# A change to a kernel

A Trainium2 kernel in Tile. Each change is traced through the code before it is run; then its result is given, and at the end why.

## The inputs

From the reference program:

~~~python
D_MODEL = 1024
BATCH = 1
SEQ = 512
DEPTH = 2
MEM_LEN = 256
N_MIXERS = 2
N_RET_LAYERS = (DEPTH + 1) // 2
N_CONV_LAYERS = DEPTH // 2
MIX_WIDTH = 2 * D_MODEL
XATTN_HEADS = 4
XATTN_WIDTH = MIX_WIDTH // 4
XATTN_HEAD_DIM = XATTN_WIDTH // XATTN_HEADS
BRANCH_WIDTH = MIX_WIDTH - XATTN_WIDTH
RET_HEADS = 8
RET_QK_DIM = D_MODEL // RET_HEADS
RET_V_DIM = BRANCH_WIDTH // RET_HEADS
CHUNK = 128
CONV_WIDTH = 31
ROPE_BASE = 10000.0
EPS = 1e-6
RET_IN_WIDTH = 2 * D_MODEL + BRANCH_WIDTH + XATTN_WIDTH + MIX_WIDTH
CONV_IN_WIDTH = 2 * BRANCH_WIDTH + XATTN_WIDTH + MIX_WIDTH
kernel_name = "hybrid_retention_conformer_memxattn"
_drawn_inputs = setup_inputs
def setup_inputs(seed: int = 0) -> dict:
    key = jax.random.key(seed)
    ks = jax.random.split(key, 20)
    f32 = jnp.float32
    nrm = lambda k, shape, scale: jax.random.normal(k, shape, f32) * scale
    x = jax.random.normal(ks[0], (BATCH, SEQ, D_MODEL), f32)
    mem = jax.random.normal(ks[1], (BATCH, MEM_LEN, D_MODEL), f32)
    offset = jax.random.randint(ks[2], (BATCH, 1), 0, 1024, dtype=jnp.int32)
    positions = offset + jnp.arange(SEQ, dtype=jnp.int32)[None, :]
    return {
        "x": x,
        "mem": mem,
        "positions": positions,
        "mem_norm_g": 1.0 + nrm(ks[3], (D_MODEL,), 0.02),
        "w_mem_kv": nrm(ks[4], (D_MODEL, 2 * XATTN_WIDTH), D_MODEL ** -0.5),
        "norm_pre_g": 1.0 + nrm(ks[5], (DEPTH, D_MODEL), 0.02),
        "norm_post_g": 1.0 + nrm(ks[6], (DEPTH, D_MODEL), 0.02),
        "ret_w_in": nrm(ks[7], (N_RET_LAYERS, D_MODEL, RET_IN_WIDTH), D_MODEL ** -0.5),
        "ret_w_out": nrm(ks[8], (N_RET_LAYERS, MIX_WIDTH, D_MODEL), MIX_WIDTH ** -0.5),
        "conv_w_in": nrm(ks[9], (N_CONV_LAYERS, D_MODEL, CONV_IN_WIDTH), D_MODEL ** -0.5),
        "conv_dw_w": nrm(ks[10], (N_CONV_LAYERS, CONV_WIDTH, BRANCH_WIDTH), CONV_WIDTH ** -0.5),
        "conv_dw_b": nrm(ks[11], (N_CONV_LAYERS, BRANCH_WIDTH), 0.02),
        "conv_ln_g": 1.0 + nrm(ks[12], (N_CONV_LAYERS, BRANCH_WIDTH), 0.02),
        "conv_ln_b": nrm(ks[13], (N_CONV_LAYERS, BRANCH_WIDTH), 0.02),
        "conv_w_out": nrm(ks[14], (N_CONV_LAYERS, MIX_WIDTH, D_MODEL), MIX_WIDTH ** -0.5),
    }
def setup_inputs(seed=0):
    import zlib
    import numpy as np
    out = dict(_drawn_inputs(seed))
    spreads = {}
    factors = {'mem_norm_g': 8.0,
     'norm_post_g': 2.702,
     'conv_ln_g': 27.524,
     'conv_ln_b': 27.15,
     'conv_dw_b': 3.322}
    for name, (base, spread) in spreads.items():
        noise = np.random.default_rng([zlib.crc32(name.encode()), seed]).standard_normal(out[name].shape)
        drawn = base * np.exp(spread * noise) if base else spread * noise
        out[name] = __import__('jax').numpy.asarray(drawn.astype(out[name].dtype))
    for name, factor in factors.items():
        out[name] = (out[name] * factor).astype(out[name].dtype)
    return out
~~~

## The kernel

This version passes the check below. Parts that the changes do not touch are left out, as marked.

~~~python
import math
from contextlib import ExitStack
import numpy as np
import concourse.bass as bass
import concourse.tile as tile
from concourse import mybir
from concourse._compat import with_exitstack
F32 = mybir.dt.float32
F32R = mybir.dt.float32r
I32 = mybir.dt.int32
AF = mybir.ActivationFunctionType
ALU = mybir.AluOpType
# ... lines 13 to 15 left out
P = 128
S = 512
NT = S // P
D = 1024
KD = D // P
M = 256
NH = 8
DK = 128
DV = 192
XH = 4
BW = 1536
NB = BW // P
CW = 31
EPS = 1e-6
SCALE = 1.0 / math.sqrt(128.0)
G = 512
# ... lines 32 to 37 stand in the diff
    return round(v / step) * step
PI1 = _bits(TWO_PI, 2.0**-12)
PI2 = _bits(TWO_PI - PI1, 2.0**-24)
# ... lines 41 to 63 left out
TA = _turns(22)
TB = _turns(12)
@with_exitstack
# ... lines 67 to 73 stand in the diff
    uid = [0]
    def nm(s):
        uid[0] += 1
        return f"{s}_{uid[0]}"
    def mm_ps():
        return ps.tile([P, 512], F32, tag="mm", bufs=4, name=nm("mm"))
    def tp_ps():
        return ps.tile([P, 512], F32, tag="tp", bufs=2, name=nm("tp"))
    def acc_ps():
        return ps.tile([P, 512], F32, tag="acc", bufs=2, name=nm("acc"))
    def big(dt, shape):
        return gp.tile(shape, dt, tag="big", bufs=8, name=nm("big"))
    def w4(shape=(P, D), dt=F32):
        return gp.tile(list(shape), dt, tag="w4", bufs=4, name=nm("w4"))
    def tiny(shape):
        return gp.tile(shape, F32, tag="tiny", bufs=32, name=nm("tiny"))
    ident = gp.tile([P, P], F32, name="ident")
    ones = gp.tile([P, P], F32, name="ones")
# ... lines 92 to 95 left out
    taps = gp.tile([P, NB, CW], F32, name="taps")
    cvec = gp.tile([P, 3, NB], F32, name="cvec")
    x1d = dp.tile([S, D], F32, name="x1d")
    nc.gpsimd.memset(nhalf, -0.5)
    nc.gpsimd.memset(ones, 1.0)
# ... lines 101 to 142 stand in the diff
        nc.tensor.matmul(dst, lh, rh, start=start, stop=False)
        nc.tensor.matmul(dst, lh, rl, start=False, stop=False)
        nc.tensor.matmul(dst, ll, rh, start=False, stop=stop)
    def proj(hT, tok_major, evac, n=S):
        cnt = n // P if tok_major else 4
        acc, unit = [], []
        def chunk(u, a):
            if not acc:
                acc.extend(mm_ps() for _ in range(cnt))
            if a == 0:
                unit[:] = next_unit()
            hi, lo = unit
            for k in range(2):
                kt = 2 * u + k
                hs = hT(kt)
                if tok_major:
                    lhs = tuple(t[:, a * P:(a + 1) * P] for t in hs)
                    split3(acc[a], lhs, (hi[:, k, :], lo[:, k, :]), kt == 0, kt == 7)
                else:
# ... lines 162 to 184 stand in the diff
                                op0=ALU.mult, op1=ALU.add)
        r = tiny([P, width])
        nc.gpsimd.tensor_tensor(out=r, in0=v, in1=nhalf[:, :width], op=ALU.pow)
        return r
    def spread(col, dg, sp):
        for t in range(NT):
            nc.vector.tensor_scalar(out=dg[:, t * P:(t + 1) * P], in0=ident,
                                    scalar1=col[:, t:t + 1], scalar2=None, op0=ALU.mult)
        nc.tensor.matmul(sp, ones, dg, start=True, stop=True)
        return sp
# ... lines 195 to 197 left out
        ss = tiny([P, 1])
        nc.scalar.activation(out=junk, in_=xt, func=AF.Square, accum_out=ss)
        return ss
    def transp(pt, xs, kp, ts_=(0, 1)):
# ... lines 202 to 223 left out
    def make_hT():
        h = [[big(F32R, [P, 4, S]) for _ in range(2)] for _ in range(2)]
        def dst(half):
# ... lines 227 to 230 left out
        return dst, get
    nc.scalar.dma_start(out=ident, in_=c_eye)
    nc.scalar.dma_start(out=gcols, in_=g_cols.rearrange("p (a k) -> p a k", a=3))
    mts = [w4() for _ in range(2)]
    for c in range(2):
# ... lines 236 to 247 stand in the diff
        nc.tensor.matmul(warm[:, :P], ones, ones, start=True, stop=True)
    memT = [big(F32R, [P, KD, M]) for _ in range(2)]
    mget = lambda kt: tuple(m[:, kt, :] for m in memT)
    mem_T = lambda kp: lambda: transpose_split(mts, kp, gcols[:, 0], mget)
    mr = {}
    def mem_rstd():
# ... lines 254 to 259 left out
    def mk_T(a):
        pt = tp_ps()
        for h in range(XH):
            nc.tensor.transpose(pt[:, h * P:(h + 1) * P], kks[a][:, h * P:(h + 1) * P], ident)
        nc.vector.tensor_copy(out=mkT[:, :, a * P:(a + 1) * P],
# ... lines 265 to 283 stand in the diff
            pe = pes[t] = w4([P, XH, M])
            mx = tiny([P, XH])
            sm = tiny([P, XH])
            for hp in range(2):
                sc = tp_ps()
# ... lines 289 to 320 left out
        def av(t):
# ... lines 322 to 326 left out
            tok = slice(t * P, (t + 1) * P)
            g = gx[:, :, tok]
            nc.vector.tensor_tensor(out=g, in0=po.rearrange("p (h n) -> p h n", h=XH), in1=g,
                                    op=ALU.mult)
# ... lines 331 to 342 stand in the diff
        return lambda a, acc: nc.scalar.activation(out=dst[:, a, :], in_=acc, func=AF.Silu)
    def out_proj(yT, layer, res, finish, junk, sides, mids=()):
        gpo = gp.tile([P, D], F32, tag="gb", bufs=1, name=nm("gpo"))
        nc.sync.dma_start(out=gpo, in_=bcast(post_g[layer], D))
        ss = [tiny([P, 2]) for _ in range(NT)]
        hold, acc, w = {}, [], []
        def mms(t, j, w):
            k = j % 2
            split3(acc[t], tuple(y[:, t * P:(t + 1) * P] for y in yT(j)),
                   (w[0][:, k, :], w[1][:, k, :]), j == 0, j == 15)
        def sumsq(t, half):
            nc.scalar.activation(out=junk(), in_=acc[t], func=AF.Square,
                                 accum_out=ss[t][:, half:half + 1])
        def lead(half, u, t):
# ... lines 357 to 360 left out
            for j in (2 * u, 2 * u + 1):
                mms(t, j, w)
            if u == 7:
                if "o0" not in hold:
                    wide = gp.tile([P, 3, NT, G], F32, tag="wide", bufs=1, name=nm("o0"))
                    hold["o0"] = wide[:, 0]
# ... lines 367 to 403 stand in the diff
        zeta = lp.tile([P, NH], F32, name="zeta")
        inv = lp.tile([P, 1], F32, name="inv")
        cosT = lp.tile([P, S], F32, name="cosT")
        sinT = lp.tile([P, S], F32, name="sinT")
# ... lines 408 to 416 left out
        def rope_tables():
# ... lines 418 to 455 left out
            for hf in range(2):
                src = slice(hf * 64, hf * 64 + 64)
# ... lines 458 to 460 left out
                nc.vector.tensor_copy(out=sinT[0:64, tok], in_=sn[src])
                ts(sinT[64:128, tok], sn[src], -1.0, 1.0, ALU.mult, ALU.mult)
        xq, gx = big(F32, [P, XH, S]), None
        yx = None
# ... lines 465 to 473 stand in the diff
        weave(proj(hT, False, evac_silu(gx)))
        yx = [big(F32R, [P, XH, S]) for _ in range(2)]
        xa = xattn(xq, gx, yx)
        weave(proj(hT, True, evac_vb(1)),
# ... lines 478 to 490 left out
        qk, mxs = {}, {}
        def evac_qk(g):
            def evac(a, acc):
# ... lines 494 to 509 stand in the diff
                sc = tp_ps()
                for c in range(NT):
                    cc = slice(c * P, (c + 1) * P)
                    nc.tensor.matmul(sc[:, cc], k[:, cc], q[:, cc], start=True, stop=True)
# ... lines 514 to 559 stand in the diff
                r = tiny([P, NT])
                nc.gpsimd.tensor_tensor(out=r, in0=var, in1=nhalf[:, :NT], op=ALU.pow)
# ... lines 562 to 572 stand in the diff
            def evac(t, acc):
                sg = w2("ra", 2)
                nc.scalar.activation(out=sg, in_=acc, func=AF.Silu)
                vv = vb[:, t, c * G:(c + 1) * G]
                nc.vector.tensor_tensor(out=vv, in0=vv, in1=sg, op=ALU.mult)
            return evac
        ym = {}
        def y_T(ct):
# ... lines 581 to 587 stand in the diff
                                        ident)
                split_y(ym[c], j, pt, nc.vector)
            return go
        weave(proj(hT, True, evac_gate(0)), head_sides(3))
# ... lines 592 to 599 stand in the diff
                nxt["dst"], nxt["get"] = make_hT()
            nc.sync.dma_start(out=x1d[t * P:(t + 1) * P, :], in_=y)
            nxt[t] = normed(y)
        def x1_T(kp):
# ... lines 604 to 610 stand in the diff
            return lp.tile(list(shape), F32, tag=tag, bufs=bufs, name=nm(tag))
        PR = 5
        PAD = CW - 1
        NOFFS = [[0, 0], [8, 8], [9, 9], [9, 9], [9, 9], [9, 9]]
        cy = gp.tile([P, NB, S], F32, tag="wide", bufs=1, name="cy")
        gls = {}
        def evac_ug(g):
            keep = {}
            def evac(a, acc):
                if a % 2 == 0:
                    keep["u"] = acc
                    return
                gl = lp.tile([P, PAD + S], F32, tag="gl", bufs=8, name=nm("gl"))
                nc.gpsimd.memset(gl[:, :PAD], 0.0)
                nc.scalar.activation(out=gl[:, PAD:], in_=acc, func=AF.Sigmoid)
                nc.vector.tensor_tensor(out=gl[:, PAD:], in0=keep["u"], in1=gl[:, PAD:],
# ... lines 627 to 663 stand in the diff
            for kp in range(4):
                transp(late["pt"][kp], [nxt[2], None], kp, (0,))
        def x1_T3():
# ... lines 667 to 793 stand in the diff
    n = g.shape[1] // G
    return g.reshape(k // 256, 2, P, n, G).transpose(3, 0, 2, 1, 4).reshape(n * (k // 256), P, 2 * G)
def _pairs(a, b, n):
    return [c for i in range(2 * n) for base in (a, b) for c in range(base + P * i, base + P * i + P)]
# ... lines 798 to 813 left out
    xi = np.broadcast_to(np.exp((idx[None, None, :] + 1) * GAMMA_LOG[None, :, None]), (P, NH, P))
# ... lines 815 to 845 left out
~~~

## The check

Each version is built for the chip and then run in the instruction-level simulator with its race detector on. The run must end, and the outputs must be finite and agree with the reference within bounds. A version can fail by a data race, a semaphore race, a deadlock, NaN or inf, wrong values, a read of memory that it has not written, or a refusal by the build. The simulator fills memory that was never written with NaN and refuses most reads of bytes that still belong to an earlier tile. Tile gives a tile its slot at its first write; tiles of one tag take their slots in the order in which the code first writes them, while other ready work may be reordered; a deadlock over slots is found when the kernel is built.

## Change 1, to the kernel above

~~~diff
--- before.py
+++ after.py
@@ -32,6 +32,9 @@
 GAMMA_LOG = np.log1p(-np.exp2(-5.0 - np.arange(NH, dtype=np.float64)))
 CHUNK_DECAY = [float(np.exp(P * g)) for g in GAMMA_LOG]
 WARM = 24
+DBG = 1
+RATE = (2.2, 2.2, 2.3, 2.3, 2.3, 2.3, 2.0, 2.0, 2.4, 2.4)
+LN = (6, 12, 14, 0, 3)
 MAGIC = 12582912.0
 TWO_PI = 2.0 * math.pi
 def _bits(v, step):
@@ -67,7 +70,9 @@
 def trunk(ctx, tc, x, mem, pos, g_cols, w_mem, post_g, w0, w1, dw_w, dw_b,
           ln_g, ln_b, c_mask, c_xi, c_zeta, c_inv, c_eye, out):
     nc = tc.nc
-    ctx.enter_context(tc.manual_schedule(engines={mybir.EngineType.PE}))
+    ET = mybir.EngineType
+    ctx.enter_context(tc.manual_schedule(
+        engines={ET.PE, ET.Activation, ET.DVE, ET.Pool, ET.SP}))
     gp = ctx.enter_context(tc.tile_pool(name="gp", bufs=1))
     ps = ctx.enter_context(tc.tile_pool(name="ps", bufs=1, space=PSUM))
     dp = ctx.enter_context(tc.tile_pool(name="dp", bufs=1, space=DRAM))
@@ -101,42 +106,63 @@
     units = [w_mem[i] for i in range(8)]
     units += [w0[i] for i in range(w0.shape[0])]
     units += [w1[i] for i in range(w1.shape[0])]
-    ready = {}
-    state = {"next": 0, "use": 0}
-    AHEAD = 3
-    def load_unit():
-        i = state["next"]
-        state["next"] += 1
-        with tc.high_priority(offset=300 if i >= 6 else 0):
-            raw = gp.tile([P, 2, G], F32, tag="wraw", bufs=3, name=nm("wraw"))
-            nc.sync.dma_start(out=raw, in_=units[i].rearrange("p (k c) -> p k c", k=2))
+    nu = len(units)
+    raws, his, los = {}, {}, {}
+    sent = {"dma": 0, "conv": 0, "use": 0}
+    held = []
+    def send(upto):
+        for i in range(sent["dma"], min(upto, sent["conv"] + 3, nu)):
+            raws[i] = gp.tile([P, 2, G], F32, tag="wraw", bufs=3, name=nm("wraw"))
+            nc.sync.dma_start(out=raws[i], in_=units[i].rearrange("p (k c) -> p k c", k=2))
+            sent["dma"] = i + 1
+    def conv_units(upto):
+        for i in range(sent["conv"], min(upto, nu)):
+            send(i + 1)
             hi = gp.tile([P, 2, G], F32R, tag="whi", bufs=5, name=nm("whi"))
             lo = gp.tile([P, 2, G], F32R, tag="wlo", bufs=5, name=nm("wlo"))
+            raw = raws.pop(i)
             nc.scalar.copy(out=hi, in_=raw)
-            if i < 8 or 56 <= i < 72 or i >= 118:
+            if i < 8 or 56 <= i < 72 or i in (73, 75, 119, 121) or i > 122:
                 nc.vector.tensor_tensor(out=lo, in0=raw, in1=hi.bitcast(F32), op=ALU.subtract)
             else:
-                cut = 256 if 71 < i < 78 else 512
                 for k in range(2):
-                    for c in range(0, G, cut):
-                        cs = (slice(None), k, slice(c, c + cut))
-                        nc.gpsimd.tensor_tensor(out=lo[cs], in0=raw[cs], in1=hi[cs].bitcast(F32),
-                                                op=ALU.subtract)
-        ready[i] = (hi, lo)
-    def next_unit():
-        while state["next"] <= state["use"] + AHEAD and state["next"] < len(units):
-            load_unit()
-        i = state["use"]
-        state["use"] += 1
-        return ready.pop(i)
-    def weave(chunks, sides=()):
+                    nc.gpsimd.tensor_tensor(out=lo[:, k], in0=raw[:, k],
+                                            in1=hi[:, k].bitcast(F32), op=ALU.subtract)
+            his[i], los[i] = hi, lo
+            sent["conv"] = i + 1
+    def prefetch():
+        n = sent["use"]
+        base = min(held) if held else n - 1
+        ahead = 0 if n < 8 else 3
+        conv_units(min(n + ahead, base + 5))
+        send(sent["conv"] + 3)
+    def next_unit(hold=False):
+        i = sent["use"]
+        sent["use"] += 1
+        if hold:
+            held.append(i)
+        conv_units(i + 1)
+        prefetch()
+        return his.pop(i), los.pop(i)
+    def release():
+        held.pop(0)
+        prefetch()
+    filler = []
+    def weave(chunks, sides=(), fill=0.0):
         at = {}
         for pos_, fn in sides:
             at.setdefault(pos_, []).append(fn)
+        due = 0.0
         for i, c in enumerate(chunks):
             c()
+            due += fill
             for fn in at.pop(i, ()):
                 fn()
+                due += fill
+            if DBG and i == len(chunks) - 1: print("filler", len(filler), due)
+            while due >= 1 and filler:
+                filler.pop(0)()
+                due -= 1
         assert not at, at
     def split3(dst, lhs, rhs, start, stop):
         (lh, ll), (rh, rl) = lhs, rhs
@@ -162,23 +188,41 @@
                     lhs = tuple(w[:, k, a * P:(a + 1) * P] for w in (hi, lo))
                     split3(acc[a][:, :n], lhs, hs, kt == 0, kt == 7)
             if u == 3:
-                with tc.high_priority(offset=400):
-                    evac(a, acc[a])
+                evac(a, acc[a])
         return [lambda u=u, a=a: chunk(u, a) for u in range(4) for a in range(cnt)]
-    def proj_halves(hT, evac):
+    def proj_halves(hT, evac, tok_major=False):
         acc, us = [], []
-        def chunk(f, a):
+        def chunk_tok(a, kh):
             if not acc:
                 acc.extend(mm_ps() for _ in range(4))
-                us.extend(next_unit() for _ in range(4))
+            for u in (2 * kh, 2 * kh + 1):
+                if len(us) <= u:
+                    us.append(next_unit(True))
+                for kt in (2 * u, 2 * u + 1):
+                    split3(acc[a], tuple(t[:, a * P:(a + 1) * P] for t in hT(kt)),
+                           tuple(w[:, kt % 2, :] for w in us[u]), kt == 0, kt == 7)
+                if a == 3:
+                    release()
+            if kh:
+                evac(a, acc[a])
+        if tok_major:
+            return [lambda a=a, kh=kh: chunk_tok(a, kh) for a0 in (0, 2) for kh in range(2)
+                    for a in (a0, a0 + 1)]
+        def chunk(f, u, a):
+            if not acc:
+                acc.extend(mm_ps() for _ in range(4))
+            if len(us) <= u:
+                us.append(next_unit(True))
             fs = slice(f * 256, (f + 1) * 256)
-            for kt in range(8):
-                w = tuple(w[:, kt % 2, a * P:(a + 1) * P] for w in us[kt // 2])
+            for kt in (2 * u, 2 * u + 1):
+                w = tuple(w[:, kt % 2, a * P:(a + 1) * P] for w in us[u])
                 split3(acc[a][:, fs], w, tuple(t[:, fs] for t in hT(kt)), kt == 0, kt == 7)
-            if f == 1:
-                with tc.high_priority(offset=400):
-                    evac(a, acc[a])
-        return [lambda f=f, a=a: chunk(f, a) for f in range(2) for a in range(4)]
+            if f == 1 and u == 3:
+                evac(a, acc[a])
+            if f == 1 and a == 3:
+                release()
+        return [lambda f=f, u=u, a=a: chunk(f, u, a)
+                for f in range(2) for u in range(4) for a in range(4)]
     def rstd_of(ss, n, width):
         v = tiny([P, width])
         nc.gpsimd.tensor_scalar(out=v, in0=ss, scalar1=1.0 / n, scalar2=EPS,
@@ -236,12 +280,13 @@
         for t in range(2):
             nc.sync.dma_start(out=mts[t][:, c * G:(c + 1) * G],
                               in_=mem[t * P:(t + 1) * P, c * G:(c + 1) * G])
-        load_unit()
+        send(c + 1)
+    send(3)
     xp = []
-    for half in range(2):
+    def x_load(half):
         xt = big(F32, [P, 2, D])
-        nc.scalar.dma_start(out=xt, in_=x[half * 256:(half + 1) * 256, :]
-                            .rearrange("(t p) d -> p t d", p=P))
+        nc.sync.dma_start(out=xt, in_=x[half * 256:(half + 1) * 256, :]
+                          .rearrange("(t p) d -> p t d", p=P))
         xp.append(xt)
     warm = mm_ps()
     for i in range(WARM):
@@ -265,19 +310,22 @@
                               in_=pt.rearrange("p (h n) -> p h n", h=XH))
     def evac_v(a, acc):
         nc.scalar.activation(out=mv[:, a, :], in_=acc, func=AF.Copy, scale=mr[a])
+    conv = lambda upto: lambda: (conv_units(upto), send(upto + 3))
     mem_T(0)()
+    conv_units(1)
     mem_T(1)()
     weave(proj(mget, True, evac_k, n=M),
-          [(1, mem_T(2)), (3, mem_T(3)), (4, mem_rstd)])
+          [(0, mem_T(2)), (0, conv(2)), (1, mem_T(3)), (2, lambda: x_load(0)), (2, conv(3)),
+           (3, mem_rstd), (4, conv(4)), (6, conv(5))])
     hdst, hT = make_hT()
     xs = {}
     def x_norm(half):
         xs[half] = [normed(xp[half][:, t, :]) for t in range(2)]
     x_T = lambda half, kp: lambda: transpose_split(xs[half], kp, gcols[:, 1], hdst(half))
-    x_norm(0)
     weave(proj(mget, True, evac_v, n=M),
-          [(1, lambda: mk_T(0)), (2, lambda: mk_T(1)), (3, lambda: x_norm(1)),
-           (4, x_T(0, 0)), (5, x_T(0, 1)), (6, x_T(0, 2)), (7, x_T(0, 3))])
+          [(0, conv(6)), (0, lambda: x_norm(0)), (1, lambda: mk_T(0)), (2, lambda: x_load(1)),
+           (2, conv(7)), (2, lambda: mk_T(1)), (4, conv(8)), (4, x_T(0, 0)), (5, x_T(0, 1)),
+           (6, conv(9)), (6, x_T(0, 2)), (7, x_T(0, 3)), (7, conv(10))])
     def xattn(xq, gx, yx):
         pes, pTs = {}, {}
         def scores(t):
@@ -331,12 +379,7 @@
             nc.scalar.copy(out=yx[0][:, :, tok], in_=g)
             nc.vector.tensor_tensor(out=yx[1][:, :, tok], in0=g,
                                     in1=yx[0][:, :, tok].bitcast(F32), op=ALU.subtract)
-        def hi(fn, t):
-            def go():
-                with tc.high_priority(offset=250):
-                    fn(t)
-            return go
-        return [(hi(scores, t), hi(p_T, t), hi(av, t)) for t in range(NT)]
+        return [tuple(lambda t=t, fn=fn: fn(t) for fn in (scores, p_T, av)) for t in range(NT)]
     def evac_copy(dst):
         return lambda a, acc: nc.scalar.copy(out=dst[:, a, :], in_=acc)
     def evac_silu(dst):
@@ -367,37 +410,38 @@
                     hold["xr"] = wide[:, 1:].rearrange("p a t c -> p (a t c)") \
                                             .rearrange("p (t d) -> p t d", t=NT)
                     nc.sync.dma_start(out=hold["xr"], in_=res.rearrange("(t p) d -> p t d", p=P))
-                with tc.high_priority(offset=300):
-                    sumsq(t, 0)
-                    nc.vector.tensor_tensor(out=hold["o0"][:, t, :], in0=acc[t], in1=gpo[:, :G],
-                                            op=ALU.mult)
+                sumsq(t, 0)
+                nc.vector.tensor_tensor(out=hold["o0"][:, t, :], in0=acc[t], in1=gpo[:, :G],
+                                        op=ALU.mult)
         def last(t, part):
-            if t == 0 and part == 0:
-                hold["w"] = [next_unit() for _ in range(4)]
+            if t == 0:
+                hold[part] = next_unit(True)
             for j in range(8 + 2 * part, 10 + 2 * part):
-                mms(t, j, hold["w"][part])
+                mms(t, j, hold[part])
+            if t == NT - 1:
+                release()
             if part < 3:
                 return
-            with tc.high_priority(offset=600):
-                sumsq(t, 1)
-                y = hold["xr"][:, t, :]
-                og = junk()
-                nc.vector.tensor_tensor(out=og, in0=acc[t], in1=gpo[:, G:], op=ALU.mult)
-                s1 = tiny([P, 1])
-                nc.vector.tensor_tensor(out=s1, in0=ss[t][:, 0:1], in1=ss[t][:, 1:2], op=ALU.add)
-                r = rstd_of(s1, D, 1)
-                for src, cs in ((hold["o0"][:, t, :], slice(0, G)), (og, slice(G, D))):
-                    nc.vector.scalar_tensor_tensor(out=y[:, cs], in0=src, scalar=r,
-                                                   in1=y[:, cs], op0=ALU.mult, op1=ALU.add)
-                finish(t, y)
+            sumsq(t, 1)
+            y = hold["xr"][:, t, :]
+            og = junk()
+            nc.vector.tensor_tensor(out=og, in0=acc[t], in1=gpo[:, G:], op=ALU.mult)
+            s1 = tiny([P, 1])
+            nc.vector.tensor_tensor(out=s1, in0=ss[t][:, 0:1], in1=ss[t][:, 1:2], op=ALU.add)
+            r = rstd_of(s1, D, 1)
+            for src, cs in ((hold["o0"][:, t, :], slice(0, G)), (og, slice(G, D))):
+                nc.vector.scalar_tensor_tensor(out=y[:, cs], in0=src, scalar=r,
+                                               in1=y[:, cs], op0=ALU.mult, op1=ALU.add)
+            finish(t, y)
         weave([lambda u=u, t=t: lead(0, u, t) for u in range(8) for t in range(NT)], sides)
         weave([lambda u=u, t=t: lead(1, u, t) for u in range(4) for t in range(NT)])
         weave([lambda t=t, p_=p_: last(t, p_) for t in range(NT) for p_ in range(4)], mids)
     def split_y(dst, j, src, lo_engine):
-        yh, yl = dst
-        nc.scalar.copy(out=yh[:, j, :], in_=src)
-        lo_engine.tensor_tensor(out=yl[:, j, :], in0=src, in1=yh[:, j, :].bitcast(F32),
-                                op=ALU.subtract)
+        yh, yl = dst[0][j], dst[1][j]
+        nc.scalar.copy(out=yh, in_=src)
+        lo_engine.tensor_tensor(out=yl, in0=src, in1=yh.bitcast(F32), op=ALU.subtract)
+    def y_pair():
+        return [[t[:, j, :] for j in range(4)] for t in (big(F32R, [P, 4, S]), big(F32R, [P, 4, S]))]
     with tc.tile_pool(name="l0", bufs=1) as lp:
         def w2(tag, bufs, shape=(P, S)):
             return lp.tile(list(shape), F32, tag=tag, bufs=bufs, name=nm(tag))
@@ -465,9 +509,8 @@
         vb = gp.tile([P, NT, BW], F32, tag="wide", bufs=1, name="vb")
         def evac_vb(c):
             return lambda t, acc: nc.scalar.copy(out=vb[:, t, c * G:(c + 1) * G], in_=acc)
-        for kp in range(4):
-            x_T(1, kp)()
-        weave(proj(hT, True, evac_vb(0)))
+        x_norm(1)
+        weave(proj_halves(hT, evac_vb(0), True), [(1 + kp, x_T(1, kp)) for kp in range(4)])
         rope_tables()
         weave(proj(hT, False, evac_copy(xq)))
         gx = big(F32, [P, XH, S])
@@ -494,16 +537,14 @@
                 qk[2 * g + a // 2, a % 2] = rope(acc, "qk"[a % 2])
             return evac
         def load_mx(g):
-            mx = mxs[g] = w2("mx", 1, [P, 2, 2, P])
+            mx = mxs[g] = w2("mx", 2, [P, 2, 2, P])
             for i, c in enumerate((c_mask, c_xi)):
                 nc.sync.dma_start(out=mx[:, i], in_=c[:, 2 * g * P:(2 * g + 2) * P]
                                   .rearrange("p (h n) -> p h n", h=2))
-        def head(h):
+        def head(h, at):
             vs = slice(h * DV, (h + 1) * DV)
             hold = {}
-            def first():
-                if h // 2 not in mxs:
-                    load_mx(h // 2)
+            def score():
                 mask, xi = (mxs[h // 2][:, i, h % 2, :].rearrange("p (o n) -> p o n", o=1)
                             for i in range(2))
                 q, k = qk[h, 0], qk[h, 1]
@@ -514,46 +555,52 @@
                 sT = hold["sT"] = w2("sT", 2, [P, NT, P])
                 nc.vector.tensor_tensor(out=sT, in0=sc.rearrange("p (c n) -> p c n", c=NT),
                                         in1=mask.broadcast_to([P, NT, P]), op=ALU.mult)
+                qx = hold["qx"] = w2("qx", 2, [P, 3, P])
+                nc.gpsimd.tensor_tensor(out=qx, in0=q[:, P:].rearrange("p (c n) -> p c n", c=3),
+                                        in1=xi.broadcast_to([P, 3, P]), op=ALU.mult)
+            def keys():
+                k = qk[h, 1]
                 kp = tp_ps()
                 for c in range(NT - 1):
                     cc = slice(c * P, (c + 1) * P)
                     nc.tensor.transpose(kp[:, cc], k[:, cc], ident)
-                kz = hold["kz"] = w2("kz", 1, [P, 3 * P])
+                kz = hold["kz"] = w2("kz", 2, [P, 3 * P])
                 nc.scalar.activation(out=kz, in_=kp[:, :3 * P], func=AF.Copy,
                                      scale=zeta[:, h:h + 1])
-                qx = hold["qx"] = w2("qx", 1, [P, 3, P])
-                nc.gpsimd.tensor_tensor(out=qx, in0=q[:, P:].rearrange("p (c n) -> p c n", c=3),
-                                        in1=xi.broadcast_to([P, 3, P]), op=ALU.mult)
-            def second():
-                st = hold["st"] = []
-                for c in range(NT - 1):
-                    if c % 2 == 0:
-                        up = tp_ps()
+            def state(cs):
+                st = hold.setdefault("st", [])
+                up = tp_ps()
+                for c in cs:
                     ud = up[:, (c % 2) * 256:(c % 2) * 256 + DV]
                     nc.tensor.matmul(ud, hold["kz"][:, c * P:(c + 1) * P], vb[:, c, vs],
                                      start=True, stop=True)
-                    s_ = lp.tile([P, DV], F32, tag="st", bufs=4, name=nm("st"))
+                for c in cs:
+                    ud = up[:, (c % 2) * 256:(c % 2) * 256 + DV]
+                    s_ = lp.tile([P, DV], F32, tag="st", bufs=5, name=nm("st"))
                     if c == 0:
                         nc.vector.tensor_copy(out=s_, in_=ud)
                     else:
                         nc.vector.scalar_tensor_tensor(out=s_, in0=st[-1], scalar=CHUNK_DECAY[h],
                                                        in1=ud, op0=ALU.mult, op1=ALU.add)
                     st.append(s_)
-            def third():
-                mvs = tiny([P, NT, 2])
-                ops = []
-                for c in range(NT):
-                    if c % 2 == 0:
-                        op = acc_ps()
+            def outs(cs):
+                if cs[0] == 0:
+                    hold["mvs"], hold["ops"] = tiny([P, NT, 2]), []
+                mvs, ops = hold["mvs"], hold["ops"]
+                op = acc_ps()
+                for c in cs:
                     od = op[:, (c % 2) * 256:(c % 2) * 256 + DV]
                     nc.tensor.matmul(od, hold["sT"][:, c, :], vb[:, c, vs], start=True, stop=c == 0)
                     if c:
                         nc.tensor.matmul(od, hold["qx"][:, c - 1, :], hold["st"][c - 1],
                                          start=False, stop=True)
+                    ops.append(od)
+                for c in cs:
                     bs = tiny([P, 6])
-                    nc.vector.bn_stats(out=bs, in_=od)
+                    nc.vector.bn_stats(out=bs, in_=ops[c])
                     nc.vector.bn_aggr(out=mvs[:, c, :], in_=bs)
-                    ops.append(od)
+                if cs[-1] < NT - 1:
+                    return
                 var = tiny([P, NT])
                 nc.gpsimd.tensor_scalar(out=var, in0=mvs[:, :, 1], scalar1=1.0, scalar2=EPS,
                                         op0=ALU.mult, op1=ALU.add)
@@ -562,11 +609,13 @@
                 for c in range(NT):
                     nc.vector.tensor_scalar(out=vb[:, c, vs], in0=ops[c], scalar1=mvs[:, c, 0:1],
                                             scalar2=r[:, c:c + 1], op0=ALU.subtract, op1=ALU.mult)
-            return first, second, third
+            parts = ((0, score), (1, keys), (3, lambda: state((0, 1))), (4, lambda: state((2,))),
+                     (5, lambda: outs((0, 1))), (6, lambda: outs((2, 3))))
+            return [(at + pos_, fn) for pos_, fn in parts]
         def head_sides(g):
-            h0, h1 = head(2 * g), head(2 * g + 1)
-            return [(4, h0[0]), (6, h0[1]), (8, h0[2]), (9, h1[0]), (11, h1[1]), (13, h1[2])]
-        weave(proj(hT, False, evac_qk(0)), [(2, xa[3][2])])
+            nxt_ = [(4, lambda: load_mx(g + 1))] if g < 3 else []
+            return nxt_ + head(2 * g, 1) + head(2 * g + 1, 8)
+        weave(proj(hT, False, evac_qk(0)), [(2, xa[3][2]), (8, lambda: load_mx(0))])
         for g in range(1, 4):
             weave(proj(hT, False, evac_qk(g)), head_sides(g - 1))
         def evac_gate(c):
@@ -581,7 +630,7 @@
             def go():
                 c, j = ct // 4, ct % 4
                 if j == 0:
-                    ym[c] = (big(F32R, [P, 4, S]), big(F32R, [P, 4, S]))
+                    ym[c] = y_pair()
                 pt = tp_ps()
                 for t in range(NT):
                     nc.tensor.transpose(pt[:, t * P:(t + 1) * P], vb[:, t, ct * P:(ct + 1) * P],
@@ -592,8 +641,9 @@
         weave(proj(hT, True, evac_gate(1)))
         weave(proj(hT, True, evac_gate(2)), [(4 + 3 * j, y_T(j)) for j in range(4)])
         def yT0(j):
-            src = yx if j < 4 else ym[(j - 4) // 4]
-            return tuple(s[:, j % 4, :] for s in src)
+            if j >= 4:
+                return tuple(s[j % 4] for s in ym[j // 4 - 1])
+            return tuple(s[:, j, :] for s in yx)
         nxt = {}
         def fin0(t, y):
             if t == 0:
@@ -604,7 +654,7 @@
             transpose_split([nxt[0], nxt[1]], kp, gcols[:, 2], nxt["dst"](0))
         out_proj(yT0, 0, x, fin0, lambda: w2("ra", 2),
                  [(2 * i, y_T(4 + i)) for i in range(8)],
-                 [(14, lambda: [x1_T(kp) for kp in range(4)])])
+                 [(12 + kp, lambda kp=kp: x1_T(kp)) for kp in range(4)])
         hT = nxt["get"]
     with tc.tile_pool(name="l1", bufs=1) as lp:
         def w2(tag, bufs, shape=(P, S)):
@@ -627,37 +677,46 @@
                                         op=ALU.mult)
                 gls[2 * g + a // 2] = gl
             return evac
+        parts, accs = {}, {}
+        def product(ct, k):
+            gl, tap = gls[ct], taps[:, ct, k:k + 1]
+            if k == 0:
+                parts[ct] = w2("part", 2)
+                nc.scalar.activation(out=parts[ct], in_=gl[:, k:k + S], func=AF.Identity,
+                                     scale=tap, bias=cvec[:, 0, ct:ct + 1])
+                return
+            pr = w2("pr", PR)
+            nc.scalar.activation(out=pr, in_=gl[:, k:k + S], func=AF.Copy, scale=tap)
+            nc.gpsimd.tensor_tensor(out=parts[ct], in0=parts[ct], in1=pr, op=ALU.add)
+        def tap_sum(ct, k, noff):
+            if k == noff:
+                accs[ct] = acc_ps()
+            gl, ac, tap = gls[ct], accs[ct], taps[:, ct, k:k + 1]
+            o = cy[:, ct, :] if k == CW - 1 else ac
+            if k == 0:
+                nc.vector.tensor_scalar(out=o, in0=gl[:, k:k + S], scalar1=tap,
+                                        scalar2=cvec[:, 0, ct:ct + 1], op0=ALU.mult, op1=ALU.add)
+                return
+            nc.vector.scalar_tensor_tensor(
+                out=o, in0=gl[:, k:k + S], scalar=tap,
+                in1=parts[ct] if k == noff else ac, op0=ALU.mult, op1=ALU.add)
+        def products(g):
+            return [lambda ct=2 * g + j, k=k: product(ct, k)
+                    for k in range(max(NOFFS[g])) for j in range(2) if k < NOFFS[g][j]]
+        def tap_sums(g):
+            return [lambda ct=2 * g + j, k=k: tap_sum(ct, k, NOFFS[g][j])
+                    for k in range(CW) for j in range(2) if k >= NOFFS[g][j]]
+        def merge(a, b, start=0.0):
+            out, m = [], 0
+            for i, f in enumerate(a):
+                out.append(f)
+                while m < len(b) and (i + 1) / len(a) >= start + (1 - start) * (m + 1) / len(b):
+                    out.append(b[m])
+                    m += 1
+            return out + b[m:]
         def conv(g):
-            pair = []
-            for j in range(2):
-                ct = 2 * g + j
-                gl = gls[ct]
-                noff = NOFFS[g][j]
-                bias = cvec[:, 0, ct:ct + 1]
-                part = w2("part", 3) if noff else None
-                for k in range(noff):
-                    tap = taps[:, ct, k:k + 1]
-                    if k == 0:
-                        nc.scalar.activation(out=part, in_=gl[:, k:k + S], func=AF.Identity,
-                                             scale=tap, bias=bias)
-                    else:
-                        pr = w2("pr", PR)
-                        nc.scalar.activation(out=pr, in_=gl[:, k:k + S], func=AF.Copy, scale=tap)
-                        nc.gpsimd.tensor_tensor(out=part, in0=part, in1=pr, op=ALU.add)
-                pair.append((ct, gl, part, noff, bias, acc_ps()))
-            for k in range(CW):
-                for ct, gl, part, noff, bias, ac in pair:
-                    if k < noff:
-                        continue
-                    o = cy[:, ct, :] if k == CW - 1 else ac
-                    tap = taps[:, ct, k:k + 1]
-                    if k == noff and not noff:
-                        nc.vector.tensor_scalar(out=o, in0=gl[:, k:k + S], scalar1=tap,
-                                                scalar2=bias, op0=ALU.mult, op1=ALU.add)
-                        continue
-                    nc.vector.scalar_tensor_tensor(
-                        out=o, in0=gl[:, k:k + S], scalar=tap,
-                        in1=part if k == noff else ac, op0=ALU.mult, op1=ALU.add)
+            nxt_ = products(g + 1) if g < 5 else []
+            filler.extend(merge(tap_sums(g), nxt_, 0.1))
         late = {}
         def x1_T2():
             late["pt"] = [tp_ps(), tp_ps(), acc_ps(), acc_ps()]
@@ -667,127 +726,161 @@
             for kp in range(4):
                 transp(late["pt"][kp], [None, nxt[3]], kp, (1,))
                 split_T(late["pt"][kp], kp, gcols[:, 2], nxt["dst"](1))
-        weave(proj_halves(hT, evac_ug(0)), [(1, x1_T2), (2, x1_T3)])
-        conv(0)
-        weave(proj(hT, False, evac_ug(1)))
-        conv(1)
-        weave(proj(hT, False, evac_ug(2)))
-        conv(2)
-        xq = big(F32, [P, XH, S])
-        weave(proj(hT, False, evac_copy(xq)))
-        weave(proj(hT, False, evac_ug(3)))
-        conv(3)
-        weave(proj(hT, False, evac_ug(4)))
-        conv(4)
-        gx = big(F32, [P, XH, S])
-        weave(proj(hT, False, evac_silu(gx)))
-        yx = [big(F32R, [P, XH, S]) for _ in range(2)]
-        xa = xattn(xq, gx, yx)
-        weave(proj(hT, False, evac_ug(5)),
-              [(1, xa[0][0]), (7, xa[0][1]), (9, xa[1][0]), (10, xa[0][2]), (15, xa[1][1])])
-        conv(5)
         NM = NB - 2
         ln = {}
-        def pair_sum(a, b):
-            o = w2("pr", PR)
-            nc.gpsimd.tensor_tensor(out=o, in0=a, in1=b, op=ALU.add)
-            return o
-        def m0_part(cp):
-            def go():
-                if cp == 0:
-                    ln["m0"] = tp_ps()
-                o = pair_sum(cy[:, 2 * cp, :], cy[:, 2 * cp + 1, :])
-                nc.tensor.matmul(ln["m0"], ones, o, start=cp == 0, stop=cp == NM // 2 - 1)
-                if cp == NM // 2 - 1:
-                    ln["m0s"] = w2("m0", 1)
-                    nc.scalar.mul(out=ln["m0s"], in_=ln["m0"], mul=1.0 / (NM * P))
-            return go
+        def gather(key, tile_):
+            if key not in ln:
+                ln[key] = tile_
+                return
+            if key + "s" not in ln:
+                ln[key + "s"] = w2("sum", 1)
+                nc.gpsimd.tensor_tensor(out=ln[key + "s"], in0=ln[key], in1=tile_, op=ALU.add)
+                return
+            nc.gpsimd.tensor_tensor(out=ln[key + "s"], in0=ln[key + "s"], in1=tile_, op=ALU.add)
+        summed = []
+        def done(g):
+            summed.append(g)
+            for ct in (2 * g, 2 * g + 1):
+                gather("ysum", cy[:, ct, :])
         def shift(ct):
             z = cy[:, ct, :]
             nc.vector.tensor_tensor(out=z, in0=z, in1=ln["m0s"], op=ALU.subtract)
-        def square(ct, tag, bufs):
-            sq = w2(tag, bufs)
+        def square(ct):
+            sq = w2("pr", PR)
             nc.scalar.activation(out=sq, in_=cy[:, ct, :], func=AF.Square)
             return sq
-        def var_part(cp):
-            def go():
-                if cp == 0:
-                    ln["var"] = tp_ps()
-                shift(2 * cp)
-                shift(2 * cp + 1)
-                o = pair_sum(square(2 * cp, "part", 3), square(2 * cp + 1, "part", 3))
-                nc.tensor.matmul(ln["var"][0:1, :], ones[:, 0:1], o, start=cp == 0, stop=False)
-            return go
+        def m0_mean():
+            if DBG: print("m0", len(filler), len(summed))
+            while len(summed) < NM // 2:
+                filler.pop(0)()
+            m0 = tp_ps()
+            nc.tensor.matmul(m0, ones, ln["ysums"], start=True, stop=True)
+            ln["m0s"] = w2("m0", 1)
+            nc.scalar.mul(out=ln["m0s"], in_=m0, mul=1.0 / (NM * P))
+            rest = filler[:]
+            del filler[:]
+            more = []
+            for ct in range(NM):
+                more.append(lambda ct=ct: shift(ct))
+                more.append(lambda ct=ct: gather("dsum", square(ct)))
+            filler.extend(merge(rest, more, 0.1) if rest else more)
+        def proj_conv(g):
+            return proj(hT, False, evac_ug(g))
+        R = RATE
+        weave(proj_halves(hT, evac_ug(0)), [(3, x1_T2), (12, x1_T3)])
+        filler.extend(tap_sums(0)[:20])
+        weave(proj_conv(1), fill=R[0])
+        while filler:
+            filler.pop(0)()
+        filler.extend(merge(tap_sums(0)[20:], products(1)))
+        filler.append(lambda: done(0))
+        weave(proj_conv(2), fill=R[1])
+        for g in range(1, 3):
+            filler.extend(merge(tap_sums(g), products(g + 1)))
+            filler.append(lambda g=g: done(g))
+        xq = big(F32, [P, XH, S])
+        weave(proj(hT, False, evac_copy(xq)), fill=R[2])
+        weave(proj_conv(3), fill=R[3])
+        weave(proj_conv(4), fill=R[4])
+        for g in range(3, 4):
+            filler.extend(merge(tap_sums(g), products(g + 1)))
+            filler.append(lambda g=g: done(g))
+        gx = big(F32, [P, XH, S])
+        weave(proj(hT, False, evac_silu(gx)), fill=R[5])
+        yx = [big(F32R, [P, XH, S]) for _ in range(2)]
+        xa = xattn(xq, gx, yx)
+        weave(proj_conv(5),
+              [(0, xa[0][0]), (3, xa[1][0]), (6, xa[0][1]), (9, xa[2][0]), (12, xa[1][1]),
+               (15, xa[0][2])], fill=R[6])
+        filler.extend(merge(tap_sums(4), products(5)))
+        filler.append(lambda: done(4))
+        filler.extend(tap_sums(5))
         gates = [None] * 3
-        def gate(c, sides):
-            gates[c] = big(F32, [P, 4, S])
-            weave(proj(hT, False, evac_silu(gates[c])), sides)
-        gate(0, [(1, xa[2][0]), (2, xa[1][2]), (7, xa[2][1]), (9, xa[3][0]), (10, xa[2][2]),
-                 (15, xa[3][1])])
-        gate(1, [(2, xa[3][2]), (4, m0_part(0)), (5, m0_part(1)), (6, m0_part(2)),
-                 (7, m0_part(3)), (11, m0_part(4))])
-        gate(2, [(1, var_part(0)), (4, var_part(1)), (7, var_part(2)), (10, var_part(3)),
-                 (13, var_part(4))])
+        def gate(c, sides, fill):
+            if c < 2:
+                g = big(F32, [P, 4, S])
+                gates[c] = [g[:, j, :] for j in range(4)]
+            else:
+                gates[c] = [lp.tile([P, PAD + S], F32, tag="gl", bufs=8, name=nm("g2"))[:, :S]
+                            for _ in range(4)]
+            weave(proj(hT, False, lambda a, acc: nc.scalar.activation(
+                out=gates[c][a], in_=acc, func=AF.Silu)), sides, fill)
+        def ln_ready():
+            if DBG: print("ready", len(filler))
+            while filler:
+                filler.pop(0)()
+            for ct in (NM, NM + 1):
+                shift(ct)
+            ln["d2"] = w2("pr", PR)
+            nc.vector.tensor_tensor(out=ln["d2"], in0=cy[:, NM, :], in1=cy[:, NM + 1, :],
+                                    op=ALU.add)
+            ln["sq"] = [ln["dsums"]] + [square(ct) for ct in (NM, NM + 1)]
         def ln_sums():
-            with tc.high_priority(offset=1500):
-                for ct in (NM, NM + 1):
-                    shift(ct)
-                el = ln["el"] = tp_ps()
-                for ct in (NM, NM + 1):
-                    nc.tensor.matmul(el, ones, cy[:, ct, :], start=ct == NM, stop=ct == NB - 1)
-                for ct in (NM, NM + 1):
-                    sq = square(ct, "part", 3)
-                    nc.tensor.matmul(ln["var"][0:1, :], ones[:, 0:1], sq, start=False,
-                                     stop=ct == NB - 1)
-                es = ln["es"] = w2("m0", 1)
-                nc.scalar.mul(out=es, in_=el, mul=1.0 / BW)
-                e2 = w2("pr", PR)
-                nc.vector.scalar_tensor_tensor(out=e2[0:1, :], in0=es[0:1, :], scalar=-float(BW),
-                                               in1=es[0:1, :], op0=ALU.mult, op1=ALU.mult)
-                vrow = ln["vrow"] = w2("pr", PR)
-                nc.vector.tensor_tensor(out=vrow[0:1, :], in0=ln["var"][0:1, :], in1=e2[0:1, :],
-                                        op=ALU.add)
-                for ct in range(NB):
-                    z = cy[:, ct, :]
-                    nc.vector.tensor_tensor(out=z, in0=z, in1=es, op=ALU.subtract)
+            el, vr = tp_ps(), tp_ps()
+            nc.tensor.matmul(el, ones, ln["d2"], start=True, stop=True)
+            for i, sq in enumerate(ln["sq"]):
+                nc.tensor.matmul(vr[0:1, :], ones[:, 0:1], sq, start=i == 0, stop=i == 2)
+            es = ln["es"] = w2("m0", 1)
+            nc.scalar.mul(out=es, in_=el, mul=1.0 / BW)
+            e2 = w2("pr", PR)
+            nc.vector.scalar_tensor_tensor(out=e2[0:1, :], in0=es[0:1, :], scalar=-float(BW),
+                                           in1=es[0:1, :], op0=ALU.mult, op1=ALU.mult)
+            vrow = ln["vrow"] = w2("pr", PR)
+            nc.vector.tensor_tensor(out=vrow[0:1, :], in0=vr[0:1, :], in1=e2[0:1, :], op=ALU.add)
+            for ct in range(3):
+                centre(ct)
+        def centre(ct):
+            z = cy[:, ct, :]
+            nc.vector.tensor_tensor(out=z, in0=z, in1=ln["es"], op=ALU.subtract)
         def ln_cols():
-            with tc.high_priority(offset=1500):
-                vcol = tp_ps()
-                for t in range(NT):
-                    nc.tensor.matmul(vcol[:, t:t + 1], ln["vrow"][0:1, t * P:(t + 1) * P],
-                                     ones[0:1, 0:1], start=True, stop=True)
-                vs_ = tiny([P, NT])
-                nc.vector.tensor_copy(out=vs_, in_=vcol[:, :NT])
-                ln["r"] = rstd_of(vs_, BW, NT)
+            vcol = tp_ps()
+            for t in range(NT):
+                nc.tensor.matmul(vcol[:, t:t + 1], ln["vrow"][0:1, t * P:(t + 1) * P],
+                                 ones[0:1, 0:1], start=True, stop=True)
+            vs_ = tiny([P, NT])
+            nc.vector.tensor_copy(out=vs_, in_=vcol[:, :NT])
+            ln["r"] = rstd_of(vs_, BW, NT)
+        def ln_spread():
+            ln["rb"] = spread(ln["r"], w2("pr", PR), acc_ps())
         ym = {}
-        def ln_out():
-            with tc.high_priority(offset=1500):
-                rb = spread(ln["r"], w2("pr", PR), acc_ps())
-                gm = {}
-                def finish_z(ct):
-                    c, j = ct // 4, ct % 4
-                    z = cy[:, ct, :]
-                    gm[ct] = nc.vector.tensor_tensor(out=z, in0=z, in1=gates[c][:, j, :],
-                                                     op=ALU.mult).ins
-                    if j == 0:
-                        ym[c] = (big(F32R, [P, 4, S]), big(F32R, [P, 4, S]))
-                    split_y(ym[c], j, z, nc.gpsimd)
-                for ct in range(NB):
-                    z = cy[:, ct, :]
-                    with tc.issue_after(gm[ct - 2]) if ct > 1 else ExitStack():
-                        nc.vector.tensor_tensor(out=z, in0=z, in1=rb, op=ALU.mult)
-                    nc.scalar.activation(out=z, in_=z, func=AF.Silu, scale=cvec[:, 1, ct:ct + 1],
-                                         bias=cvec[:, 2, ct:ct + 1])
-                    if ct:
-                        finish_z(ct - 1)
-                finish_z(NB - 1)
-        def yT1(j):
-            src = yx if j < 4 else ym[(j - 4) // 4]
-            return tuple(s[:, j % 4, :] for s in src)
+        def z_norm(ct):
+            z = cy[:, ct, :]
+            if ct > 2:
+                centre(ct)
+            nc.vector.tensor_tensor(out=z, in0=z, in1=ln["rb"], op=ALU.mult)
+            nc.scalar.activation(out=z, in_=z, func=AF.Silu, scale=cvec[:, 1, ct:ct + 1],
+                                 bias=cvec[:, 2, ct:ct + 1])
+        def z_gate(ct):
+            c, j = ct // 4, ct % 4
+            z = cy[:, ct, :]
+            nc.vector.tensor_tensor(out=z, in0=z, in1=gates[c][j], op=ALU.mult)
+            if ct in (0, 4):
+                ym[c] = y_pair()
+            if ct == 8:
+                lo = big(F32R, [P, 4, S])
+                ym[c] = [[], [lo[:, i, :] for i in range(4)]]
+            if ct >= 8:
+                ym[c][0].append(lp.tile([P, PAD + S], F32R, tag="gl", bufs=8,
+                                        name=nm("yh"))[:, :S])
+            split_y(ym[c], j, z, nc.gpsimd)
+        def z_step(ct):
+            if ct < NB:
+                z_norm(ct)
+            if ct:
+                z_gate(ct - 1)
+        gate(0, [(1, xa[3][0]), (4, xa[2][1]), (7, xa[1][2]), (9, xa[3][1]), (12, xa[2][2]),
+                 (15, xa[3][2])], R[7])
+        gate(1, [(LN[0], m0_mean)], R[8])
+        gate(2, [(LN[1], ln_ready), (LN[2], ln_sums)], R[9])
         def fin1(t, y):
             nc.sync.dma_start(out=out[t * P:(t + 1) * P, :], in_=y)
+        def yT1(j):
+            if j >= 4:
+                return tuple(s[j % 4] for s in ym[j // 4 - 1])
+            return tuple(s[:, j, :] for s in yx)
         out_proj(yT1, 1, x1d, fin1, lambda: w2("pr", PR),
-                 [(0, ln_sums), (3, ln_cols), (5, ln_out)])
+                 [(LN[3], ln_cols), (LN[4], ln_spread)]
+                 + [(LN[4] + (i + 1) // 2, lambda i=i: z_step(i)) for i in range(NB + 1)])
 def _units(w, cols):
     k = w.shape[0]
     g = np.ascontiguousarray(w[:, cols]) if cols is not None else w
~~~

### Trace

1. The hunks in order.
   - Constants `DBG`, `RATE`, `LN`.
   - `manual_schedule` extended from PE to PE, Activation, DVE, Pool and SP.
   - Weight loader split into `send`, `conv_units`, `prefetch`, `release` (`wraw` 3, `whi`/`wlo` 5); `weave` gains `filler`.
   - `proj_halves` takes units one at a time and gains a token-major form.
   - `x_load` moves to the sync queue and into the weave; priorities are removed.
   - `last` takes units singly; `split_y` takes lists.
   - Heads are cut into six parts (`mx`, `kz`, `qx` 2 slots, `st` 5).
   - Layer 1: `product`, `tap_sum`, `merge`, new layer-norm sums, and gates and `yh` placed in tag `gl`.

2. With five engines in code order, a slot deadlock needs a tile first written at a point where every slot of its tag still has an access later in the code. Each tag is therefore counted in code order.

3. Weights. `send` stops at `sent["conv"] + 3`, so raw tiles conv..conv+2 are live: 3 of 3. Without a hold, unit i gives n=i+1, base=i and conversion up to i+4, so four units i..i+3 are live. With holds the bound is `base + 5`, at most five.
   - Token-major `proj_halves`, units 8..11: held [8] converts up to 12, and held [8,9] up to 13, which is 8..12, exactly five. Chunk 5 is (a=3, kh=0); it releases 8 after unit 8's last matmul, then base 9, n=12 gives min(15,14)=14, which is 9..13.
   - `last` asks at t=0 and releases at t=3, part by part, in the order held.
   - Early phase: `ahead` is 0 for n<8; unit 7 gives n=8 and converts 8..10, so `conv(9)` and `conv(10)` do nothing. This closes.

4. Are the token-major operands written in time? Chunks run (0,0),(1,0),(0,1),(1,1),(2,0),(3,0),(2,1),(3,1). `x_T(1, kp)` follows chunk 1+kp. Chunk 4 reads kt 0..3 of tokens 256..383, so kp 0 and 1, emitted after chunks 1 and 2. Chunk 6 reads kt 4..7, emitted after 3 and 4. In layer 1, `x1_T3` follows chunk 12 and f=1 starts at chunk 16. Closed.

5. Tag `big`, 8 slots.
   - Memory phase: memT 2, xp 2, hT 4 = 8.
   - xq's first write follows `x_norm(1)` and the memory projections: hT 4, xq, gx, yx 2 = 8.
   - `ym[0]` in the `evac_gate(2)` weave: hT 4, yx 2, ym 2 = 8.
   - In `last`, j is 8..15, so `yx` and `ym[0]` are dead. `x1_T` at 12..15 writes 4 new tiles beside `ym[1]` and `ym[2]`: 8. It needs `nxt[0]` and `nxt[1]`, made at chunks 3 and 7.

6. Heads. Positions reach 14 of 15. `mx` g+1 loads while g is live: 2 of 2. The two `op` tiles of a head are its whole `acc` use, and both are read before the next head's `outs`.
   - Can `start` of the second group in a bank destroy the first? In `outs`, c's two matmuls finish before c+1 starts. The Trainium skill's PSUM page says `first_mm` clears bits, not data, so a finished group survives.
   - `state((2,))` at +4 precedes `outs((2, 3))` at +6, which reads `st[1]` and `st[2]`. `evac_gate(0)` touches columns 0..511 while heads 6 and 7 use 1152..1535. Closed.

7. The filler: could a lambda run before its `gls` entry exists?
   - `tap_sums(0)[:20]` runs in `proj_conv(1)` (35 pops available); leftovers are flushed.
   - Next 42+16+1=59; `proj_conv(2)` pops 35, leaving 24.
   - Then 46+18+1=65 and 44+18+1=63 are added: 152. `products(3)`, needing `gls[6]`, begins after 89 pops. The xq projection and `proj_conv(3)` pop 36 each, 72 in all, so `gls[6]` exists first. `proj_conv(4)` pops 36, leaving 44.
   - Plus 63 is 107. gx pops 36, leaving 71; `proj_conv(5)` pops 2.0×22=44, leaving 27. `products(4)` has `gls[8]` already.
   - `products(5)` is queued after `proj_conv(5)`. No missing key.

8. Tags `part` (2) and `acc` (2). In `merge(46, 18)` the first product comes after three tap sums, as 3/46 ≥ 1/18. The first two are `tap_sum(2, 8)` and `tap_sum(3, 8)`, the last readers of both old parts. With 44, 3/44 ≥ 1/18 also. Each new `accs` pair starts after the old pair's k=30. `late["pt"]` ends at chunk 12, before any tap sum. The bank that `av` takes for `po` is left out, so no finding rests on it.

9. Tag `gl`, 8 slots. `gls[8]` and `gls[9]` come in `proj_conv(4)`, when 0 and 1 are finished within the first 24 entries. `gls[10]` and `gls[11]` come after group 1's sums. `gates[2]` starts at chunk 12 of `gate(2)`, before `ln_ready`, with at most gls 10 and 11 unfinished: 6. `yh` adds 4 to 4 gates after the flush: 8. Closed.

10. Mean. In `gate(0)` 44 pops leave 27+107−44=90; six chunks of `gate(1)` pop 14, leaving 76. `m0_mean` pops 32 more, until `done(4)`, so cy 0..9 are complete and `ysums` holds ten tiles. The remaining 44 are merged with shifts and squares, each shift before its square.
   - Tag `sum` has one slot: `dsums` is written after the `m0` matmul, the last reader of `ysums`.
   - After the shift the first ten tiles sum to zero per token, so `el` from cy 10+11, over BW, is the remaining mean; `vr` sums `dsums` and two squares, and `e2` removes BW·es². The arithmetic agrees.
   - `es` takes the `m0` slot after `shift(11)`. `pr` holds at most d2 and two squares, then e2 and vrow: within 5.

11. Output of layer 1. `z_step(1)` and `z_step(2)` fall at position 4, so `ym[0]` indices 0 and 1 precede chunk 8 (u=2, j=4,5). `z_gate(11)` is at 9, before `wide` is rewritten at chunk 28. `big`: gates[0] dies at ct 3, before `ym[1]` at ct 4; at ct 8 only `lo` is added. `rb` holds one `acc` bank after all tap sums end.

12. Tag `w4` in xattn: if `pT` also lives there, pe2, pe1, pT0, pT1 make 4 at position 12, then pe1 is freed; `gate(0)` likewise peaks at 4.

13. Legality. Pool ops (`gather`, `product` adds, `qx`, the lo halves) read SBUF only, as the skill's rule that GpSimd cannot touch PSUM requires. `vrow` has one PSUM input. Layer 0 grows by 2+1.5+1.5+0.75=5.75 KiB; the rope tags are left out, so its total cannot be formed. Layer 1 trades one `part` for one `sum`.

14. No count exceeds its tag and no read precedes its writer. The riskiest new access is the reuse of `gl` for `gates[2]` and `yh`, closed by `while filler:` in `ln_ready`. Unseen space and the bank of `po` keep some doubt. The forecast is a pass.

Verdict before the run: it passes the check (chance of passing: 77 in 100).

### Result

The version passed the check.

## Why change 1 passed

A near version deadlocked:

~~~text
DeadlockException: Deadlock detected!
Tile part_1006_5764 (needed by I-5765, InstActivation from kernel.py::746) is waiting for a slot of tag 'part' of pool 'l1' (bufs=2); all of that tag's slots are held by part_972_5535, part_977_5565.
Tile mm_1018_5821 (needed by I-5832, InstMatmult from kernel.py::167) is waiting for a slot of tag 'mm' of pool 'ps' (bufs=4); all of that tag's slots are held by mm_982_5615, mm_983_5616, mm_984_5617, mm_985_5618.
Tile wraw_1009_5771 (needed by I-5772, InstDMACopy from kernel.py::115) is waiting for a slot of tag 'wraw' of pool 'gp' (bufs=3); all of that tag's slots are held by wraw_1003_5725, wraw_988_5624, wraw_994_5670.
[cut]
~~~

From that version to this one:

~~~diff
--- before.py
+++ after.py
@@ -33,4 +33,5 @@
 CHUNK_DECAY = [float(np.exp(P * g)) for g in GAMMA_LOG]
 WARM = 24
+DBG = 1
 RATE = (2.2, 2.2, 2.3, 2.3, 2.3, 2.3, 2.0, 2.0, 2.4, 2.4)
 LN = (6, 12, 14, 0, 3)
@@ -159,4 +160,5 @@
                 fn()
                 due += fill
+            if DBG and i == len(chunks) - 1: print("filler", len(filler), due)
             while due >= 1 and filler:
                 filler.pop(0)()
@@ -736,5 +738,7 @@
                 return
             nc.gpsimd.tensor_tensor(out=ln[key + "s"], in0=ln[key + "s"], in1=tile_, op=ALU.add)
+        summed = []
         def done(g):
+            summed.append(g)
             for ct in (2 * g, 2 * g + 1):
                 gather("ysum", cy[:, ct, :])
@@ -743,8 +747,11 @@
             nc.vector.tensor_tensor(out=z, in0=z, in1=ln["m0s"], op=ALU.subtract)
         def square(ct):
-            sq = w2("part", 2)
+            sq = w2("pr", PR)
             nc.scalar.activation(out=sq, in_=cy[:, ct, :], func=AF.Square)
             return sq
         def m0_mean():
+            if DBG: print("m0", len(filler), len(summed))
+            while len(summed) < NM // 2:
+                filler.pop(0)()
             m0 = tp_ps()
             nc.tensor.matmul(m0, ones, ln["ysums"], start=True, stop=True)
@@ -800,4 +807,5 @@
                 out=gates[c][a], in_=acc, func=AF.Silu)), sides, fill)
         def ln_ready():
+            if DBG: print("ready", len(filler))
             while filler:
                 filler.pop(0)()
~~~

The place closest to breaking is `m0_mean`. Recounting the pops, `filler` holds 76 entries there: 32 that end with `done(4)`, then the 44 of `tap_sums(5)`. `while len(summed) < NM // 2:` pops those 32 first, so all ten tiles are in `ysums`. Only `tap_sums(5)` is left to merge, and its first two entries are the last readers of the two live `part` tiles. `square` also takes `pr` instead of `part`.

The near version had neither. `merge(rest, more, 0.1)` over 76 and 20 entries puts the first square after entry 15, while `tap_sum(10, 9)` and `tap_sum(11, 9)` are entries 33 and 34. The message's activation is the one in `square`; the two holders are likely the parts of ct 10 and 11. Their last reads, `tap_sum(10, 9)` and `tap_sum(11, 9)` on the DVE, come later in code order and wait for five more products of ct 10 and 11, which by count stand behind the square on the Activation engine; the `mm` and `wraw` waits likely follow from it.

By count, `dsums` would also have wanted the one `sum` slot after entry 22, before `done(4)` at 32 still adds to `ysums` (not run).

The rule, from the message and the code: a first write is safe when some slot's last access comes earlier in the manual order, and it deadlocks when every holder's last access depends on work behind that write. No program was built from the near version, so nothing of it ran.

On a chip. No chip run of this version is shown, and a pass in the simulator leaves that open.

The trace in hindsight. The forecast was right. Step 10 decided it: "`m0_mean` pops 32 more, until `done(4)`" is the line that keeps `part` and `sum` within their slots, with squares in `pr`. Step 8's `part` count supports it. Step 14 ranks the `gl` reuse as riskiest, though the near run broke at a square in the queue that `m0_mean` merges. Step 12 rests on a guess that `pT` lives in `w4`, step 8 leaves the bank of `po` open, and step 13 leaves the space total open. The pass settles these for the build and simulator.

To carry over. When side work is merged into a queue under manual engine order, count the queue at the merge point and check that each new tile's tag has a slot that is not still held by a tile whose last access stands later in that queue.
